# A change to a kernel

A Trainium2 kernel in Tile for eight cores. Each change is traced through the code before it is run; then its result is given, and at the end why.

## The inputs

From the reference program:

~~~python
D_MODEL = 1024
BATCH = 1
SEQ = 2048
DEPTH = 1
D_MIX = 2 * D_MODEL
M_WIDTH = D_MIX // 2
M_HEADS = 4
M_HD = M_WIDTH // M_HEADS
M_CHUNK = 64
CONV_K = 4
A_WIDTH = D_MIX - M_WIDTH
A_HEADS = 8
A_VHD = A_WIDTH // A_HEADS
A_QKD = A_VHD // 2
Q_BLOCK = 128
N_BUCKETS = 32
MAX_DIST = 128
EPS = 1e-6
SPLIT_SIZES = (M_WIDTH, M_WIDTH, M_WIDTH, M_WIDTH, M_WIDTH, M_HEADS, M_HEADS,
               A_WIDTH, A_WIDTH, A_WIDTH, A_WIDTH)
D_IN = 5 * M_WIDTH + 2 * M_HEADS + 4 * A_WIDTH
kernel_name = "hymba_mlstm_diffattn_hybrid"
_drawn_inputs = setup_float32
def setup_float32(seed: int = 0) -> dict:
    key = jax.random.key(0)
    ks = jax.random.split(key, 20)
    f32 = jnp.float32
    nrm = lambda k, s: jax.random.normal(k, s, f32)
    return {
        "x": nrm(ks[0], (BATCH, SEQ, D_MODEL)),
        "c": nrm(ks[1], (BATCH, D_MODEL)),
        "norm_w": 1.0 + 0.02 * nrm(ks[2], (DEPTH, D_MODEL)),
        "w_ada": 0.3 * D_MODEL ** -0.5 * nrm(ks[3], (DEPTH, D_MODEL, 3 * D_MODEL)),
        "b_ada": 0.01 * nrm(ks[4], (DEPTH, 3 * D_MODEL)),
        "w_in": D_MODEL ** -0.5 * nrm(ks[5], (DEPTH, D_MODEL, D_IN)),
        "b_i": 0.1 * nrm(ks[6], (DEPTH, M_HEADS)),
        "b_f": jnp.linspace(3.0, 6.0, M_HEADS, dtype=f32)[None, :] + 0.1 * nrm(ks[7], (DEPTH, M_HEADS)),
        "conv_q_w": CONV_K ** -0.5 * nrm(ks[8], (DEPTH, CONV_K, M_WIDTH)),
        "conv_k_w": CONV_K ** -0.5 * nrm(ks[9], (DEPTH, CONV_K, M_WIDTH)),
        "m_norm_w": 1.0 + 0.02 * nrm(ks[10], (DEPTH, M_WIDTH)),
        "lambda_q1": 0.1 * nrm(ks[11], (DEPTH, A_QKD)),
        "lambda_k1": 0.1 * nrm(ks[12], (DEPTH, A_QKD)),
        "lambda_q2": 0.1 * nrm(ks[13], (DEPTH, A_QKD)),
        "lambda_k2": 0.1 * nrm(ks[14], (DEPTH, A_QKD)),
        "a_norm_w": 1.0 + 0.02 * nrm(ks[15], (DEPTH, A_VHD)),
        "rel_bias": 0.5 * nrm(ks[16], (N_BUCKETS, A_HEADS)),
        "w_out": D_MIX ** -0.5 * nrm(ks[17], (DEPTH, D_MIX, D_MODEL)),
        "final_norm_w": 1.0 + 0.02 * nrm(ks[18], (D_MODEL,)),
    }
def setup_float32(seed=0):
    import zlib
    import numpy as np
    out = dict(_drawn_inputs(seed))
    spreads = {}
    factors = {'norm_w': 8.0,
     'b_ada': 8.0,
     'b_i': 200.0,
     'b_f': 2.739,
     'conv_q_w': 4.28,
     'conv_k_w': 4.174,
     'm_norm_w': 150.683,
     'lambda_q1': 6.966,
     'lambda_k1': 8.0,
     'lambda_q2': 8.0,
     'lambda_k2': 8.0,
     'a_norm_w': 120.134,
     'rel_bias': 5.043,
     'final_norm_w': 25.344}
    for name, (base, spread) in spreads.items():
        noise = np.random.default_rng([zlib.crc32(name.encode()), seed]).standard_normal(out[name].shape)
        drawn = base * np.exp(spread * noise) if base else spread * noise
        out[name] = __import__('jax').numpy.asarray(drawn.astype(out[name].dtype))
    for name, factor in factors.items():
        out[name] = (out[name] * factor).astype(out[name].dtype)
    return out
def setup_inputs():
    return {k: jnp.asarray(v).astype(jnp.bfloat16) for k, v in setup_float32(0).items()}
~~~

## The kernel

This version passes the check below. Parts that the changes do not touch are left out, as marked.

~~~python
import numpy as np
import ml_dtypes
import concourse.bass as bass
from concourse import mybir
from concourse.kernels.custom_comms.mesh import tile_mesh_allgather_device, tile_mesh_alltoall_device
F32 = mybir.dt.float32
BF = mybir.dt.bfloat16
FH = mybir.dt.float16
AF = mybir.ActivationFunctionType
ALU = mybir.AluOpType
AX = mybir.AxisListType
G8 = [list(range(8))]
LN64 = float(np.log(64.0))
def input_shard_spec():
    c8 = ("core_a", "core_b", "hbm")
    h4 = ("core_a", "core_b")
    return {
        "w_ada": (None, None, c8),
        "b_ada": (None, c8),
        "b_i": (None, h4),
        "b_f": (None, h4),
        "conv_q_w": (None, None, c8),
        "conv_k_w": (None, None, c8),
        "rel_bias": (None, c8),
    }
def _consts():
# ... lines 27 to 34 left out
    oh = np.zeros((33, 383), np.float32)
# ... lines 36 to 41 left out
    pair = np.tile(np.eye(64, dtype=np.float32), (2, 2))
    return ident, tri, anti, mask, np.ascontiguousarray(oh[:, ::-1]), pair
def kernel(tc, ins, outs):
# ... lines 45 to 51 left out
    val_d = nc.dram_tensor("val_d", [383], FH, kind="Internal")
# ... lines 53 to 57 left out
    with ExitStack() as es:
        OV = es.enter_context(tc.tile_pool(name="over", bufs=1))
        P = es.enter_context(tc.tile_pool(name="keep", bufs=1))
        R = es.enter_context(tc.tile_pool(name="rot", bufs=2))
        PS = es.enter_context(tc.tile_pool(name="ps", bufs=2, space=bass.MemoryType.PSUM))
        K = 1024
        RB = 56 * K
        RC = 88 * K
        def ov(shape, dt, name, off):
            return OV.tile(shape, dt, name=name, offset=off)
        def sbk():
            return PS.tile([128, 512], F32, name="sbk", tag="sbk", bufs=4)
        def mid():
            return PS.tile([128, 512], F32, name="mid", tag="mid")
        def sm():
            return PS.tile([128, 512], F32, name="sm", tag="sm")
        rows = P.tile([16, 128], BF, name="rows")
# ... lines 75 to 78 left out
        cf = P.tile([128, 384], F32, name="cf")
        nc.scalar.dma_start(out=cf[:], in_=c_f32[:, :])
        identf, tri, pairm = cf[:, 0:128], cf[:, 128:256], cf[:, 256:384]
        bada = P.tile([3, 128], BF, name="bada")
        nc.scalar.dma_start(out=bada[:], in_=ins["b_ada"][0].rearrange("(j p) -> j p", p=128))
        ch = P.tile([128, 256], FH, name="ch")
# ... lines 85 to 87 left out
        def xload(q):
            nc.sync.dma_start(out=xt[q][:], in_=x[512 * q : 512 * q + 512, :].rearrange("(a p) d -> p a d", p=128))
        xload(0)
        neghalf = P.tile([128, 16], F32, name="neghalf")
        nc.gpsimd.memset(neghalf[:], -0.5)
        onesr = P.tile([1, 128], F32, name="onesr")
        nc.gpsimd.memset(onesr[:], 1.0)
        ones2 = P.tile([128, 128], F32, name="ones2")
        nc.gpsimd.memset(ones2[:], 1.0)
        thc = P.tile([8, 128], F32, name="thc")
        nc.scalar.activation(out=thc[:], in_=rows[0:8, :], func=AF.Tanh, scale=0.5)
        sc8 = P.tile([16, 128], F32, name="sc8")
# ... lines 100 to 103 left out
        cT = P.tile([128, 8], FH, name="cT")
        nc.vector.tensor_scalar(out=cT[:], in0=pt[:, 0:8], scalar1=0.5, scalar2=None, op0=ALU.mult)
        nwT = P.tile([128, 8], F32, name="nwT")
        nc.vector.tensor_copy(out=nwT[:], in_=pt[:, 8:16])
        badf = P.tile([3, 128], F32, name="badf")
# ... lines 109 to 111 left out
        bcol = P.tile([128, 3], F32, name="bcol")
# ... lines 113 to 117 left out
        own = P.tile([128, 3], F32, name="own")
# ... lines 119 to 121 left out
        agin = P.tile([3, 128], F32, name="agin")
# ... lines 123 to 128 left out
        md = P.tile([128, 24], F32, name="md")
        nc.vector.tensor_copy(out=md[:], in_=pg[:, 0:24])
        shiftT = md[:, 0:8]
        gT = P.tile([128, 8], F32, name="gT")
# ... lines 133 to 136 left out
        def wload(dst, src, n):
            nc.sync.dma_start(out=w[:, :, dst : dst + n], in_=w_in[:, :, bass.ds(src, n)])
        wload(0, pid * 128, 128)
        wload(128, pid * 128 + 1024, 128)
        cb = P.tile([128, 256], BF, name="cb")
        nc.sync.dma_start(out=cb[:], in_=c_bf[:, :])
        identb, maskb = cb[:, 0:128], cb[:, 128:256]
        cw = P.tile([4, 256], BF, name="cw")
# ... lines 145 to 153 left out
        lamr = P.tile([1, 4, 64], BF, name="lamr")
        for i, k in enumerate(("lambda_q1", "lambda_q2", "lambda_k1", "lambda_k2")):
            nc.sync.dma_start(out=lamr[:, i, :], in_=ins[k][:, :])
        oh = ov([33, 383], F32, "oh", 54 * K + 256)
        nc.sync.dma_start(out=oh[:], in_=c_oh[:, :])
        rbb = P.tile([32, 1], BF, name="rbb")
        nc.sync.dma_start(out=rbb[:], in_=ins["rel_bias"][:, :])
        nwr = P.tile([9, 128], BF, name="nwr")
        nc.sync.dma_start(out=nwr[0:8, :], in_=ins["m_norm_w"][0].rearrange("(k p) -> k p", p=128))
        nc.sync.dma_start(out=nwr[8:9, :], in_=ins["a_norm_w"][:, :])
        gbr = P.tile([1, 2], BF, name="gbr")
# ... lines 165 to 175 left out
        def rstat(q):
            ss = R.tile([128, 4], F32, name="ss")
# ... lines 178 to 184 left out
            rs = R.tile([128, 4], F32, name="rs")
            nc.gpsimd.tensor_scalar(out=ss[:], in0=ss[:], scalar1=1.0 / 1024, scalar2=1e-6, op0=ALU.mult, op1=ALU.add)
            nc.gpsimd.tensor_tensor(out=rs[:], in0=ss[:], in1=neghalf[:, 0:4], op=ALU.pow)
            dg = R.tile([128, 4, 128], FH, name="dgx", bufs=4)
# ... lines 189 to 191 left out
        def hgen(a, b):
            for cch in range(a, b):
                dg = dgs[cch] if cch in dgs else rstat(cch)
                for k in range(8):
                    ph = mid()
                    for t in range(4):
                        nc.tensor.matmul(ph[:, t * 128 : t * 128 + 128], xt[cch][:, t, k * 128 : k * 128 + 128], dg[:, t, :], start=True, stop=True)
                    dst = hT[:, k, cch * 512 : cch * 512 + 512]
                    if k % 2:
                        nc.vector.tensor_scalar(out=dst, in0=ph[:], scalar1=gT[:, k : k + 1], scalar2=shiftT[:, k : k + 1], op0=ALU.mult, op1=ALU.add)
                    else:
                        nc.scalar.activation(out=dst, in_=ph[:], func=AF.Identity, scale=gT[:, k : k + 1], bias=shiftT[:, k : k + 1])
                    yield 512
        qks, vms = {}, {}
        halo = P.tile([128, 2, 4], BF, name="halo")
        nc.gpsimd.memset(halo[:], 0.0)
        aq = P.tile([128, 2048], FH, name="aq")
        kz = [P.tile([128, 2048], FH, name=f"kz{m}") for m in range(2)]
        nc.gpsimd.memset(kz[0][64:128, :], 0.0)
        nc.gpsimd.memset(kz[1][0:64, :], 0.0)
        va = P.tile([128, 16, 128], FH, name="va")
        ga = P.tile([128, 16, 128], BF, name="ga")
        gat = P.tile([128, 16, 2], F32, name="gat")
        stA = P.tile([128, 8, 388], BF, name="stA", tag="stA")
        stB = P.tile([64, 8, 388], BF, name="stB")
        stD = P.tile([64, 8, 388], BF, name="stD")
        stages = {0: stA, 1: stB, 2: stD}
        for t_ in (stA, stB, stD):
            nc.gpsimd.memset(t_[:, :, 257:258], 0.0)
            nc.gpsimd.memset(t_[:, :, 387:388], 0.0)
        ALL = slice(0, 128)
        def dests(c):
            if c < 8:
                return [(ALL, stA, c)]
            st = stB if c < 12 else stD
            return [(slice(64 * h, 64 * h + 64), st, 2 * (c % 4) + h) for h in range(2)]
        dgc = P.tile([128, 8, 128], BF, name="dgc")
        def pgates(a, b):
            for tp in range(a, b):
                yield from pgate(tp)
        def pg_late():
            yield from pgates(4, 8)
            yield from gates()
        def pgate(tp):
# ... lines 236 to 244 left out
            ta = R.tile([128, 2, 128], BF, name="ta")
# ... lines 246 to 249 left out
        def proj(cch):
            tk = slice(cch * 512, cch * 512 + 512)
            qk = OV.tile([128, 4, 512], BF, name="qk", offset=RC, bufs=3)
            own = R.tile([128, 2, 512], BF, name="qko")
            vm = R.tile([128, 4, 129], BF, name="vm", bufs=3)
# ... lines 255 to 257 left out
            def conv(j):
                y = mid()
                for tp in range(4):
                    nc.tensor.matmul(y[:], dgc[:, 4 * j + tp, :], raws[j][:, 1 + tp : 513 + tp], start=(tp == 0), stop=(tp == 3))
                th = R.tile([128, 512], BF, name="cth", bufs=2)
                nc.scalar.activation(out=th[:], in_=y[:], func=AF.Tanh, scale=0.5)
                nc.vector.scalar_tensor_tensor(out=own[:, j, :], in0=th[:], scalar=1.0, in1=y[:], op0=ALU.add, op1=ALU.mult)
            def group(col):
                ph = mid()
                for k in range(8):
                    nc.tensor.matmul(ph[:], w[:, k, col : col + 128], hT[:, k, tk], start=(k == 0), stop=(k == 7))
                    if k % 2 and k < 7:
                        yield 1024
                return ph
            for j in range(2):
                ph = yield from group(j * 128)
                raw = R.tile([128, 516], BF, name="raw", bufs=2)
# ... lines 275 to 291 left out
            def exchange():
                evq = ov([128, 8, 1024], BF, f"evq{cch}", RB)
                tile_mesh_allgather_device(tc, evq[:], own[:].rearrange("p a b -> p (a b)"), "R p f -> S p R f", replica_groups=G8)
                nc.sync.dma_start(out=qk[:].rearrange("p a b -> p (a b)"), in_=evq[:, bass.ds(hid * 2, 2), :].rearrange("p a b -> p (a b)"))
# ... lines 296 to 300 left out
            for t in range(4):
# ... lines 302 to 309 left out
                tz = R.tile([128, 256], BF, name="tz")
                nc.scalar.activation(out=tz[:], in_=pb[:, 128:384], func=AF.Tanh, scale=0.5)
                u = R.tile([128, 128], BF, name="u")
                nc.vector.scalar_tensor_tensor(out=u[:], in0=tz[:, 128:256], scalar=1.0, in1=pb[:, 256:384], op0=ALU.add, op1=ALU.mult)
                for ps_, st, b in dests(tt):
                    nc.vector.scalar_tensor_tensor(out=st[:, b, 258:386], in0=tz[ps_, 0:128], scalar=1.0, in1=u[ps_, :], op0=ALU.add, op1=ALU.mult)
                yield 1024
        def segs_of(qb):
            ke = (qb + 1) * 128
            return [(s0, min(s0 + 512, ke)) for s0 in range(0, ke, 512)]
        def s_unit(qb, st, si, m):
# ... lines 321 to 332 left out
            pp = R.tile([128, 512], FH, name="pp", bufs=16)
# ... lines 334 to 336 left out
        def s_start(qb):
            return {
                "nm": R.tile([128, 2, 4], F32, name="nm", bufs=3),
                "l": R.tile([128, 2, 4], F32, name="l", bufs=3),
                "p": {},
            }
        def s_end(qb, st):
            ns = len(segs_of(qb))
            nm, l = st["nm"], st["l"]
            cf_ = R.tile([128, 2, 4], F32, name="cf_", bufs=3)
            if ns == 1:
                nc.vector.reciprocal(out=cf_[:, :, 0], in_=l[:, :, 0])
                nc.vector.tensor_tensor(out=cf_[:, :, 0], in0=cf_[:, :, 0], in1=lamv[:], op=ALU.mult)
            else:
                mm = R.tile([128, 2], F32, name="mm")
                nc.vector.tensor_reduce(out=mm[:], in_=nm[:, :, 0:ns], axis=AX.X, op=ALU.min)
                ee = R.tile([128, 2, 4], F32, name="ee")
                nc.vector.tensor_tensor(out=ee[:, :, 0:ns], in0=mm[:].unsqueeze(2).to_broadcast([128, 2, ns]), in1=nm[:, :, 0:ns], op=ALU.subtract)
                nc.scalar.activation(out=ee[:, :, 0:ns], in_=ee[:, :, 0:ns], func=AF.Exp)
                nc.vector.tensor_tensor(out=l[:, :, 0:ns], in0=l[:, :, 0:ns], in1=ee[:, :, 0:ns], op=ALU.mult)
                lt = R.tile([128, 2], F32, name="lt")
                nc.vector.tensor_reduce(out=lt[:], in_=l[:, :, 0:ns], axis=AX.X, op=ALU.add)
                nc.vector.reciprocal(out=lt[:], in_=lt[:])
                nc.vector.tensor_tensor(out=lt[:], in0=lt[:], in1=lamv[:], op=ALU.mult)
                nc.vector.tensor_tensor(out=cf_[:, :, 0:ns], in0=ee[:, :, 0:ns], in1=lt[:].unsqueeze(2).to_broadcast([128, 2, ns]), op=ALU.mult)
            dg = R.tile([128, 2, 4, 128], FH, name="dga")
            for m in range(2):
                for si in range(ns):
                    nc.vector.tensor_scalar(out=dg[:, m, si, :], in0=identh, scalar1=cf_[:, m, si : si + 1], scalar2=None, op0=ALU.mult)
            st["dg"] = dg
            st["po"] = None
        def w_unit(qb, st, g):
            s0, s1 = segs_of(qb)[g]
            n = s1 - s0
            pw = mid()
            for i in range(n // 128):
                for m in range(2):
                    nc.tensor.matmul(pw[:, i * 128 : i * 128 + 128], st["p"][m, g][:, i * 128 : i * 128 + 128], st["dg"][:, m, g, :], start=(m == 0), stop=(m == 1))
            wt = R.tile([128, 512], FH, name="wt", bufs=3)
            nc.scalar.copy(out=wt[:, 0:n], in_=pw[:, 0:n])
            st["wt", g] = wt
            return 2 * n
        def av_unit(qb, st, g):
# ... lines 380 to 386 left out
            if s1 == (qb + 1) * 128:
                sq = R.tile([128, 128], BF, name="sqa")
                s2 = R.tile([128, 1], F32, name="s2")
                nc.scalar.activation(out=sq[:], in_=po[:, 0:128], func=AF.Square, accum_out=s2[:])
                for ps_, stg, b in dests(qb):
                    nc.vector.tensor_tensor(out=stg[:, b, 0:128], in0=po[ps_, 0:128], in1=ga[ps_, qb, :], op=ALU.mult)
                    nc.vector.tensor_copy(out=stg[:, b, 386:387], in_=s2[ps_, :])
            return s1 - s0
        LAG = 2
        def attn_all():
            wq, avq, step = [], [], 0
            def pop_w():
                qb, st, g, ready = wq.pop(0)
                avq.append((qb, st, g))
                return w_unit(qb, st, g)
            for qb in range(16):
                st = s_start(qb)
                ns = len(segs_of(qb))
                for si in range(ns):
                    yield s_unit(qb, st, si, 0)
                    if wq and wq[0][3] <= step:
                        yield pop_w()
                    yield s_unit(qb, st, si, 1)
                    if len(avq) > 1 or (avq and not (wq and wq[0][3] <= step)):
                        yield av_unit(*avq.pop(0))
                    step += 1
                s_end(qb, st)
                wq += [(qb, st, g, step + LAG) for g in range(ns)]
                if qb in (3, 7, 11, 13):
                    yield -1
            while wq or avq:
                if wq:
                    yield pop_w()
                if len(avq) > 1 or not wq:
                    yield av_unit(*avq.pop(0))
            yield -1
        gg = {}
        def gates():
            li = P.tile([128, 16], F32, name="li")
            nc.vector.tensor_scalar(out=li[:], in0=gat[:, :, 0], scalar1=sconst[:, 26:27], scalar2=None, op0=ALU.add)
            f = P.tile([128, 16], F32, name="f")
            nc.vector.tensor_scalar(out=f[:], in0=gat[:, :, 1], scalar1=sconst[:, 27:28], scalar2=None, op0=ALU.add)
            e = P.tile([128, 16], F32, name="e")
# ... lines 430 to 432 left out
            lf = P.tile([128, 16], F32, name="lf")
# ... lines 434 to 438 left out
            tot = P.tile([128, 16], F32, name="tot")
            nc.vector.tensor_copy(out=tot[:], in_=pc[:, 16:32])
            inc = P.tile([128, 17], F32, name="inc")
            nc.vector.memset(inc[:, 0:1], 0.0)
            nc.vector.tensor_tensor_scan(out=inc[:, 1:17], data0=ones2[:, 0:16], data1=tot[:], initial=0.0, op0=ALU.mult, op1=ALU.add)
            B = P.tile([128, 16], F32, name="B")
            nc.vector.tensor_tensor(out=B[:], in0=pc[:, 0:16], in1=inc[:, 0:16], op=ALU.add)
            a = P.tile([128, 16], F32, name="a")
# ... lines 447 to 450 left out
            aT = P.tile([16, 128], F32, name="aT")
            nc.vector.tensor_copy(out=aT[:], in_=pa[0:16, 0:128])
            cm = P.tile([16, 128], F32, name="cm")
# ... lines 454 to 457 left out
            cr = P.tile([1, 16], F32, name="cr")
            nc.vector.tensor_copy(out=cr[:], in_=pb_[0:1, 0:16])
            mr = P.tile([1, 17], F32, name="mr")
# ... lines 461 to 465 left out
            mpc = P.tile([16, 1], F32, name="mpc")
            nc.vector.tensor_copy(out=mpc[:], in_=pd[0:16, 0:1])
            Mt = P.tile([128, 128], BF, name="Mt")
            nc.gpsimd.memset(Mt[:], 0.0)
            nc.vector.tensor_scalar(out=Mt[0:16, :], in0=cm[:], scalar1=mpc[:], scalar2=None, op0=ALU.max)
            Mtf = P.tile([16, 128], F32, name="Mtf")
            nc.vector.tensor_copy(out=Mtf[:], in_=Mt[0:16, :])
            mrb = P.tile([1, 17], BF, name="mrb")
            nc.vector.tensor_copy(out=mrb[:], in_=mr[:])
            mrf = P.tile([1, 17], F32, name="mrf")
# ... lines 476 to 480 left out
            Mc = P.tile([128, 33], F32, name="Mc")
            nc.vector.tensor_copy(out=Mc[:], in_=pe_[:, 0:33])
            M, Mp, Me = Mc[:, 0:16], Mc[:, 16:32], Mc[:, 17:33]
            ex = P.tile([128, 4, 16], F32, name="ex")
# ... lines 485 to 489 left out
            ab = P.tile([128, 16], F32, name="ab")
            nc.vector.tensor_scalar(out=ab[:], in0=a[:], scalar1=-LN64, scalar2=None, op0=ALU.add)
            nidb = P.tile([128, 16], BF, name="nidb")
            nc.vector.tensor_scalar(out=nidb[:], in0=identb[:, 0:16], scalar1=-1.0, scalar2=None, op0=ALU.mult)
            gg.update(wq=ex[:, 0, :], dec=ex[:, 1, :], ws=ex[:, 2, :], em=ex[:, 3, :], ab=ab, Mt=Mt, nidb=nidb)
        C = P.tile([128, 258], F32, name="C")
        nc.gpsimd.memset(C[:], 0.0)
        cbf = [None]
        def m_head(c):
# ... lines 499 to 509 left out
            D = R.tile([128, 128], BF, name="D")
            nc.scalar.activation(out=D[:], in_=pd[:, 0:128], func=AF.Exp, bias=gg["ab"][:, c : c + 1])
            W = R.tile([128, 128], BF, name="W")
            nc.vector.tensor_tensor(out=W[:], in0=pd[:, 128:256], in1=D[:], op=ALU.mult)
            kw = None
            if c < 15:
                kw = R.tile([128, 256], BF, name="kw")
                nc.scalar.activation(out=kw[:], in_=pk, func=AF.Copy, scale=gg["ws"][:, c : c + 1])
            return W, kw
        def m_body(c, W, kw):
            tk = slice(c % 4 * 128, c % 4 * 128 + 128)
            qk = [qks[c // 4][:, j, :] for j in range(4)]
            vm = vms[c // 4][:, c % 4, :]
            pn = sm()
            if c:
                for d in range(2):
                    nc.tensor.matmul(pn[:, 129:258], qk[2 * d][:, tk], cbf[0][:, d * 129 : d * 129 + 129], start=(d == 0), stop=(d == 1))
            nc.tensor.matmul(pn[:, 0:129], W[:], vm, start=True, stop=True)
            if c:
                tmp = R.tile([128, 129], F32, name="tmp")
                nc.scalar.activation(out=tmp[:], in_=pn[:, 129:258], func=AF.Copy, scale=gg["wq"][:, c : c + 1])
            for ps_, st, b in dests(c):
                if c:
                    nc.vector.tensor_tensor(out=st[:, b, 128:257], in0=pn[ps_, 0:129], in1=tmp[ps_, :], op=ALU.add)
                else:
                    nc.vector.tensor_copy(out=st[:, b, 128:257], in_=pn[ps_, 0:129])
                den = st[:, b, 256:257]
                nc.vector.scalar_tensor_tensor(out=den, in0=den, scalar=-1.0, in1=den, op0=ALU.mult, op1=ALU.max)
                nc.vector.tensor_tensor(out=den, in0=den, in1=gg["em"][ps_, c : c + 1], op=ALU.max)
        def m_state(c, kw):
            vm = vms[c // 4][:, c % 4, :]
            pC = sm()
            for d in range(2):
                nc.tensor.matmul(pC[:, d * 129 : d * 129 + 129], kw[:, d * 128 : d * 128 + 128], vm, start=True, stop=True)
            nc.vector.scalar_tensor_tensor(out=C[:], in0=C[:], scalar=gg["dec"][:, c : c + 1], in1=pC[:, 0:258], op0=ALU.mult, op1=ALU.add)
            cn = R.tile([128, 258], BF, name="cn")
            nc.scalar.copy(out=cn[:], in_=C[:])
            return cn
        def mlstm4(cch):
            heads = {}
            for c in range(4 * cch, 4 * cch + 5):
                if c < 4 * cch + 4:
                    heads[c] = m_head(c)
                    yield 768
                p = c - 1
                if p >= 4 * cch:
                    W, kw = heads.pop(p)
                    cn = m_state(p, kw) if p < 15 else None
                    yield 258
                    m_body(p, W, kw)
                    cbf[0] = cn
                    yield 387
        gbc, gbc2 = ov([128, 1024], F32, "gbc", 44 * K), ov([128, 512], F32, "gbc2", 52 * K)
        fnw, fnw2 = ov([128, 1024], BF, "fnw", 50 * K), ov([128, 512], BF, "fnw2", 54 * K)
        xrA, xrB = ov([128, 1024], BF, "xrA", 48 * K), ov([128, 512], BF, "xrB", 55 * K)
        xrD = P.tile([128, 512], BF, name="xrD")
        T0 = {0: 0, 1: 1024, 2: 1536}
        acts = {}
        def outconst():
            nc.sync.dma_start(out=fnw[:], in_=ins["final_norm_w"][:].partition_broadcast(128))
            nc.sync.dma_start(out=xrA[:], in_=x[bass.ds(pid * 128, 128), :])
            for pc, xr in ((1, xrB), (2, xrD)):
                for h in range(2):
                    nc.sync.dma_start(out=xr[64 * h : 64 * h + 64, :], in_=x[bass.ds(pid * 64 + T0[pc], 64), 512 * h : 512 * h + 512])
            gcol = md[:, 16:24]
            for hf in range(2):
                pgb = mid()
                for j in range(4):
                    nc.tensor.matmul(pgb[:, j * 128 : j * 128 + 128], gcol[:, 4 * hf + j : 4 * hf + j + 1].to_broadcast([128, 128]), identf, start=True, stop=True)
                nc.vector.tensor_copy(out=gbc[:, hf * 512 : hf * 512 + 512], in_=pgb[:])
                hs, pp_ = slice(hf * 512, hf * 512 + 512), slice(64 * hf, 64 * hf + 64)
                nc.vector.tensor_copy(out=gbc2[pp_, :], in_=gbc[pp_, hs])
                nc.vector.tensor_copy(out=fnw2[pp_, :], in_=fnw[pp_, hs])
        def a2a(pc):
            T = 64 if pc else 128
            act = ov([T, 8, 388], BF, f"act{pc}", RC + 8 * K)
            tile_mesh_alltoall_device(tc, act[:], stages[pc][:], replica_groups=G8)
            acts[pc] = act
        def outp(pc):
            T = 64 if pc else 128
            act = acts[pc]
            num, den, gmv = act[:, :, 128:256], act[:, 0:8:2, 256], act[:, :, 258:386]
            ssq = act[:, :, 386]
            v = R.tile([T, 12], F32, name=f"v{T}")
            nc.vector.tensor_scalar(out=v[:, 4:12], in0=ssq, scalar1=1.0 / 128, scalar2=1e-6, op0=ALU.mult, op1=ALU.add)
            bst = R.tile([T, 8, 6], F32, name=f"bst{T}")
            mv = R.tile([T, 4, 2], F32, name=f"mv{T}")
            for b in range(8):
                nc.vector.bn_stats(out=bst[:, b, :], in_=num[:, b, :])
            for h in range(4):
                nc.vector.bn_aggr(out=mv[:, h, :], in_=bst[:, 2 * h : 2 * h + 2, :])
            d2 = R.tile([T, 4], F32, name=f"d2{T}")
            nc.vector.tensor_tensor(out=d2[:], in0=den, in1=den, op=ALU.mult)
            nc.vector.scalar_tensor_tensor(out=v[:, 0:4], in0=d2[:], scalar=1e-6, in1=mv[:, :, 1], op0=ALU.mult, op1=ALU.add)
            rr = R.tile([T, 12], F32, name=f"rr{T}")
            nc.gpsimd.tensor_tensor(out=rr[:], in0=v[:], in1=neghalf[0:T, 0:12], op=ALU.pow)
            aT_ = ov([128, 16, T], BF, f"aT{pc}", 32 * K)
            for b in range(8):
                nc.scalar.activation(out=act[:, b, 0:128], in_=act[:, b, 0:128], func=AF.Copy, scale=rr[:, 4 + b : 5 + b])
            for h in range(4):
                nc.vector.tensor_scalar(out=num[:, 2 * h : 2 * h + 2, :], in0=num[:, 2 * h : 2 * h + 2, :], scalar1=mv[:, h, 0:1], scalar2=rr[:, h : h + 1], op0=ALU.subtract, op1=ALU.mult)
                nc.vector.tensor_tensor(out=num[:, 2 * h : 2 * h + 2, :], in0=num[:, 2 * h : 2 * h + 2, :], in1=gmv[:, 2 * h : 2 * h + 2, :], op=ALU.mult)
            yield 1
            for g in (1, 0):
                pk = PS.tile([128, 8, T], BF, name="pk2", tag="mid")
                for j in range(8):
                    nc.tensor.transpose(pk[:, j, :], act[:, j, 128 - 128 * g : 256 - 128 * g], identb[0:T, 0:T])
                    if j == 3:
                        yield 512
                if g:
                    nc.scalar.activation(out=aT_[:, 8:16, :], in_=pk[:], func=AF.Copy, scale=wsc[:, 8:9])
                else:
                    nc.vector.tensor_tensor(out=aT_[:, 0:8, :], in0=pk[:], in1=wsc[:, 0:8].unsqueeze(2).to_broadcast([128, 8, T]), op=ALU.mult)
                yield 512
            order = list(range(8, 16)) + list(range(8))
            zs = R.tile([128, 2], F32, name="zs")
            if T == 128:
                z = ov([128, 1024], F32, f"z{pc}", 36 * K)
                for hf in range(2):
                    py = mid()
                    hs = slice(hf * 512, hf * 512 + 512)
                    for i, kt in enumerate(order):
                        nc.tensor.matmul(py[:], aT_[:, kt, :], (wom if kt < 8 else woa)[:, kt % 8, hs], start=(i == 0), stop=(i == 15))
                        if i % 2:
                            yield 1024
                    nc.vector.tensor_tensor(out=z[:, hs], in0=py[:], in1=gbc[:, hs], op=ALU.mult)
                    nc.vector.tensor_tensor(out=z[:, hs], in0=z[:, hs], in1=xrA[:, hs], op=ALU.add)
                zj = ov([128, 1024], BF, f"zj{pc}", 42 * K)
                nc.scalar.activation(out=zj[:], in_=z[:], func=AF.Square, accum_out=zs[:, 0:1])
                tot = zs[:, 0:1]
            else:
                z = ov([128, 512], F32, f"z{pc}", 36 * K)
                py = mid()
                for i, kt in enumerate(order):
                    for hf in range(2):
                        nc.tensor.matmul(py[64 * hf : 64 * hf + 64, :], aT_[:, kt, :], (wom if kt < 8 else woa)[:, kt % 8, hf * 512 : hf * 512 + 512], start=(i == 0), stop=(i == 15))
                    if i % 2:
                        yield 1024
                nc.vector.tensor_tensor(out=z[:], in0=py[:], in1=gbc2[:], op=ALU.mult)
                nc.vector.tensor_tensor(out=z[:], in0=z[:], in1=(xrB if pc == 1 else xrD)[:], op=ALU.add)
                zj = ov([128, 512], BF, f"zj{pc}", 42 * K)
                nc.scalar.activation(out=zj[:], in_=z[:], func=AF.Square, accum_out=zs[:, 0:1])
                pz = sm()
                nc.tensor.matmul(pz[:, 0:1], pairm, zs[:, 0:1], start=True, stop=True)
                tot = pz[:, 0:1]
            nc.vector.tensor_scalar(out=zs[:, 1:2], in0=tot, scalar1=1.0 / 1024, scalar2=1e-6, op0=ALU.mult, op1=ALU.add)
            zr = R.tile([128, 1], F32, name="zr")
            nc.gpsimd.tensor_tensor(out=zr[:], in0=zs[:, 1:2], in1=neghalf[:, 0:1], op=ALU.pow)
            zo = ov([T, 1024], BF, f"zo{pc}", 40 * K)
            if T == 128:
                nc.vector.scalar_tensor_tensor(out=zo[:], in0=z[:], scalar=zr[:], in1=fnw[:], op0=ALU.mult, op1=ALU.mult)
            else:
                for hf in range(2):
# ... lines 663 to 666 left out
            nc.sync.dma_start(out=out[0, T0[pc] : T0[pc] + 8 * T, :].rearrange("(r p) d -> p r d", p=T), in_=ev[:])
        def run(streams):
            live = [[g, tot, 0] for g, tot in streams]
            while live:
                it = min(live, key=lambda v: v[2] / v[1])
                c = next(it[0], None)
                if c is None or c < 0:
                    live.remove(it)
                else:
                    it[2] += c
        def chain(*gs):
            for g in gs:
                yield from g
        def a2a_gen(pc):
            a2a(pc)
            yield 1
        def outconst_gen():
            outconst()
            yield 1024
        run([(hgen(0, 1), 1)])
        sconst = P.tile([128, 28], F32, name="sconst")
        def conv_consts():
            pcb = PS.tile([128, 1024], BF, name="pcb", tag="sm")
            for j in range(2):
                nc.tensor.transpose(pcb[:, 4 * j : 4 * j + 4], cw[:, 128 * j : 128 * j + 128], identb[0:4, 0:4])
            nc.vector.tensor_copy(out=sconst[:, 0:8], in_=pcb[:, 0:8])
            for i in range(8):
                nc.vector.tensor_scalar(out=dgc[:, i, :], in0=identb, scalar1=sconst[:, i : i + 1], scalar2=None, op0=ALU.mult)
# ... lines 695 to 698 left out
        nwf = P.tile([9, 128], F32, name="nwf")
        nc.vector.tensor_copy(out=nwf[:], in_=nwr[:])
        nc.tensor.transpose(pcw[:, 16:25], nwf[:], identf[0:9, 0:9])
        lp = P.tile([1, 2, 64], F32, name="lp")
        nc.vector.tensor_tensor(out=lp[:], in0=lamr[:, 0:2, :], in1=lamr[:, 2:4, :], op=ALU.mult)
        ls = P.tile([1, 8], F32, name="ls")
# ... lines 705 to 711 left out
        lamv = P.tile([128, 2], F32, name="lamv")
        nc.vector.memset(lamv[:], 1.0)
        nc.vector.tensor_copy(out=lamv[:, 1:2], in_=sconst[:, 25:26])
        rbx = P.tile([33, 1], F32, name="rbx")
# ... lines 716 to 719 left out
        vrow = P.tile([1, 383], FH, name="vrow")
        nc.vector.tensor_copy(out=vrow[:], in_=pv[0:1, 0:383])
        nc.scalar.dma_start(out=val_d[:].unsqueeze(0), in_=vrow[:])
        bt = P.tile([128, 256], FH, name="bt")
        nc.scalar.dma_start(out=bt[:], in_=bass.AP(val_d, 0, [[1, 128], [1, 256]]))
        wsc = P.tile([128, 9], F32, name="wsc")
# ... lines 726 to 731 left out
        late[0]()
        att = attn_all()
        cost = [5 * 128 * (qb + 1) + 512 for qb in range(16)]
        atot = [sum(cost[a:b]) for a, b in ((0, 4), (4, 8), (8, 12), (12, 14), (14, 16))]
        run([(att, atot[0]), (chain(hgen(2, 4), pgates(0, 8), gates()), 40000), (proj(1), 39000)])
        woa = ov([128, 8, 1024], BF, "woa", RB + 16 * K)
        w_out = ins["w_out"][0].rearrange("(k p) n -> p k n", p=128)
        nc.sync.dma_start(out=woa[:], in_=w_out[:, 8:16, :])
        run([(att, atot[1]), (chain(mlstm4(0), mlstm4(1)), 11400), (proj(2), 39000)])
        run([(att, atot[2]), (mlstm4(2), 5700), (proj(3), 39000)])
        wom = ov([128, 8, 1024], BF, "wom", RB)
        nc.sync.dma_start(out=wom[:], in_=w_out[:, 0:8, :])
        a2a(0)
        run([(att, atot[3]), (mlstm4(3), 4500), (chain(outconst_gen(), outp(0)), 20000)])
        a2a(1)
        run([(att, atot[4]), (outp(1), 9500)])
        a2a(2)
        run([(outp(2), 1)])
~~~

## The check

Each version is built for the chip and then run in the instruction-level simulator with its race detector on. The run must end, and the outputs must be finite and agree with the reference within bounds. A version can fail by a data race, a semaphore race, a deadlock, NaN or inf, wrong values, a read of memory that it has not written, or a refusal by the build. The simulator fills memory that was never written with NaN and refuses most reads of bytes that still belong to an earlier tile. Tile gives a tile its slot at its first write; tiles of one tag take their slots in the order in which the code first writes them, while other ready work may be reordered; a deadlock over slots is found when the kernel is built.

## Change 1, to the kernel above

~~~diff
--- before.py
+++ after.py
@@ -61,8 +61,8 @@
         R = es.enter_context(tc.tile_pool(name="rot", bufs=2))
         PS = es.enter_context(tc.tile_pool(name="ps", bufs=2, space=bass.MemoryType.PSUM))
         K = 1024
-        RB = 56 * K
-        RC = 88 * K
+        RB = 56 * K + 512
+        RC = 88 * K + 512
         def ov(shape, dt, name, off):
             return OV.tile(shape, dt, name=name, offset=off)
         def sbk():
@@ -154,7 +154,7 @@
         lamr = P.tile([1, 4, 64], BF, name="lamr")
         for i, k in enumerate(("lambda_q1", "lambda_q2", "lambda_k1", "lambda_k2")):
             nc.sync.dma_start(out=lamr[:, i, :], in_=ins[k][:, :])
-        oh = ov([33, 383], F32, "oh", 54 * K + 256)
+        oh = ov([33, 383], F32, "oh", 54 * K)
         nc.sync.dma_start(out=oh[:], in_=c_oh[:, :])
         rbb = P.tile([32, 1], BF, name="rbb")
         nc.sync.dma_start(out=rbb[:], in_=ins["rel_bias"][:, :])
@@ -212,19 +212,16 @@
         va = P.tile([128, 16, 128], FH, name="va")
         ga = P.tile([128, 16, 128], BF, name="ga")
         gat = P.tile([128, 16, 2], F32, name="gat")
-        stA = P.tile([128, 8, 388], BF, name="stA", tag="stA")
-        stB = P.tile([64, 8, 388], BF, name="stB")
-        stD = P.tile([64, 8, 388], BF, name="stD")
-        stages = {0: stA, 1: stB, 2: stD}
-        for t_ in (stA, stB, stD):
-            nc.gpsimd.memset(t_[:, :, 257:258], 0.0)
-            nc.gpsimd.memset(t_[:, :, 387:388], 0.0)
-        ALL = slice(0, 128)
+        TP = {0: 128, 1: 64, 2: 64}
+        stm = {pc: P.tile([TP[pc], 8, 258], BF, name=f"stm{pc}") for pc in range(3)}
+        sta = {pc: P.tile([TP[pc], 8, 130], BF, name=f"sta{pc}") for pc in range(3)}
+        for pc in range(3):
+            nc.gpsimd.memset(stm[pc][:, :, 129:130], 0.0)
+            nc.gpsimd.memset(sta[pc][:, :, 129:130], 0.0)
         def dests(c):
             if c < 8:
-                return [(ALL, stA, c)]
-            st = stB if c < 12 else stD
-            return [(slice(64 * h, 64 * h + 64), st, 2 * (c % 4) + h) for h in range(2)]
+                return [(slice(0, 128), 0, c)]
+            return [(slice(64 * h, 64 * h + 64), 1 if c < 12 else 2, 2 * (c % 4) + h) for h in range(2)]
         dgc = P.tile([128, 8, 128], BF, name="dgc")
         def pgates(a, b):
             for tp in range(a, b):
@@ -311,8 +308,8 @@
                 nc.scalar.activation(out=tz[:], in_=pb[:, 128:384], func=AF.Tanh, scale=0.5)
                 u = R.tile([128, 128], BF, name="u")
                 nc.vector.scalar_tensor_tensor(out=u[:], in0=tz[:, 128:256], scalar=1.0, in1=pb[:, 256:384], op0=ALU.add, op1=ALU.mult)
-                for ps_, st, b in dests(tt):
-                    nc.vector.scalar_tensor_tensor(out=st[:, b, 258:386], in0=tz[ps_, 0:128], scalar=1.0, in1=u[ps_, :], op0=ALU.add, op1=ALU.mult)
+                for ps_, pc, b in dests(tt):
+                    nc.vector.scalar_tensor_tensor(out=stm[pc][:, b, 130:258], in0=tz[ps_, 0:128], scalar=1.0, in1=u[ps_, :], op0=ALU.add, op1=ALU.mult)
                 yield 1024
         def segs_of(qb):
             ke = (qb + 1) * 128
@@ -388,11 +385,12 @@
                 sq = R.tile([128, 128], BF, name="sqa")
                 s2 = R.tile([128, 1], F32, name="s2")
                 nc.scalar.activation(out=sq[:], in_=po[:, 0:128], func=AF.Square, accum_out=s2[:])
-                for ps_, stg, b in dests(qb):
-                    nc.vector.tensor_tensor(out=stg[:, b, 0:128], in0=po[ps_, 0:128], in1=ga[ps_, qb, :], op=ALU.mult)
-                    nc.vector.tensor_copy(out=stg[:, b, 386:387], in_=s2[ps_, :])
+                for ps_, pc, b in dests(qb):
+                    nc.vector.tensor_tensor(out=sta[pc][:, b, 0:128], in0=po[ps_, 0:128], in1=ga[ps_, qb, :], op=ALU.mult)
+                    nc.vector.tensor_copy(out=sta[pc][:, b, 128:129], in_=s2[ps_, :])
             return s1 - s0
         LAG = 2
+        hooks = {}
         def attn_all():
             wq, avq, step = [], [], 0
             def pop_w():
@@ -412,7 +410,9 @@
                     step += 1
                 s_end(qb, st)
                 wq += [(qb, st, g, step + LAG) for g in range(ns)]
-                if qb in (3, 7, 11, 13):
+                if qb in hooks:
+                    hooks[qb]()
+                if qb in (3, 7, 11):
                     yield -1
             while wq or avq:
                 if wq:
@@ -528,12 +528,13 @@
             if c:
                 tmp = R.tile([128, 129], F32, name="tmp")
                 nc.scalar.activation(out=tmp[:], in_=pn[:, 129:258], func=AF.Copy, scale=gg["wq"][:, c : c + 1])
-            for ps_, st, b in dests(c):
+            for ps_, pc, b in dests(c):
+                st = stm[pc]
                 if c:
-                    nc.vector.tensor_tensor(out=st[:, b, 128:257], in0=pn[ps_, 0:129], in1=tmp[ps_, :], op=ALU.add)
+                    nc.vector.tensor_tensor(out=st[:, b, 0:129], in0=pn[ps_, 0:129], in1=tmp[ps_, :], op=ALU.add)
                 else:
-                    nc.vector.tensor_copy(out=st[:, b, 128:257], in_=pn[ps_, 0:129])
-                den = st[:, b, 256:257]
+                    nc.vector.tensor_copy(out=st[:, b, 0:129], in_=pn[ps_, 0:129])
+                den = st[:, b, 128:129]
                 nc.vector.scalar_tensor_tensor(out=den, in0=den, scalar=-1.0, in1=den, op0=ALU.mult, op1=ALU.max)
                 nc.vector.tensor_tensor(out=den, in0=den, in1=gg["em"][ps_, c : c + 1], op=ALU.max)
         def m_state(c, kw):
@@ -559,11 +560,12 @@
                     m_body(p, W, kw)
                     cbf[0] = cn
                     yield 387
-        gbc, gbc2 = ov([128, 1024], F32, "gbc", 44 * K), ov([128, 512], F32, "gbc2", 52 * K)
-        fnw, fnw2 = ov([128, 1024], BF, "fnw", 50 * K), ov([128, 512], BF, "fnw2", 54 * K)
-        xrA, xrB = ov([128, 1024], BF, "xrA", 48 * K), ov([128, 512], BF, "xrB", 55 * K)
+        gbc, gbc2 = ov([128, 1024], F32, "gbc", 44 * K), ov([128, 512], F32, "gbc2", RC + 6 * K)
+        fnw, fnw2 = ov([128, 1024], BF, "fnw", RC + 4 * K), ov([128, 512], BF, "fnw2", RC + 8 * K)
+        xrA, xrB = ov([128, 1024], BF, "xrA", 48 * K), ov([128, 512], BF, "xrB", RC + 9 * K)
         xrD = P.tile([128, 512], BF, name="xrD")
         T0 = {0: 0, 1: 1024, 2: 1536}
+        AOFF = {0: 50 * K + 256, 1: RC + 10 * K, 2: 50 * K + 256}
         acts = {}
         def outconst():
             nc.sync.dma_start(out=fnw[:], in_=ins["final_norm_w"][:].partition_broadcast(128))
@@ -580,47 +582,100 @@
                 hs, pp_ = slice(hf * 512, hf * 512 + 512), slice(64 * hf, 64 * hf + 64)
                 nc.vector.tensor_copy(out=gbc2[pp_, :], in_=gbc[pp_, hs])
                 nc.vector.tensor_copy(out=fnw2[pp_, :], in_=fnw[pp_, hs])
+        def a2a_m(pc):
+            T = TP[pc]
+            actm = ov([T, 8, 258], BF, f"actm{pc}", AOFF[pc])
+            tile_mesh_alltoall_device(tc, actm[:], stm[pc][:], replica_groups=G8)
+            acts[pc, "m"] = actm
+        def a2a_a(pc):
+            T = TP[pc]
+            acta = ov([T, 8, 130], BF, f"acta{pc}", AOFF[pc] + 4128)
+            tile_mesh_alltoall_device(tc, acta[:], sta[pc][:], replica_groups=G8)
+            acts[pc, "a"] = acta
         def a2a(pc):
-            T = 64 if pc else 128
-            act = ov([T, 8, 388], BF, f"act{pc}", RC + 8 * K)
-            tile_mesh_alltoall_device(tc, act[:], stages[pc][:], replica_groups=G8)
-            acts[pc] = act
-        def outp(pc):
-            T = 64 if pc else 128
-            act = acts[pc]
-            num, den, gmv = act[:, :, 128:256], act[:, 0:8:2, 256], act[:, :, 258:386]
-            ssq = act[:, :, 386]
-            v = R.tile([T, 12], F32, name=f"v{T}")
-            nc.vector.tensor_scalar(out=v[:, 4:12], in0=ssq, scalar1=1.0 / 128, scalar2=1e-6, op0=ALU.mult, op1=ALU.add)
+            a2a_m(pc)
+            a2a_a(pc)
+        def rsqrt(out_, in_):
+            nc.scalar.activation(out=out_, in_=in_, func=AF.Ln)
+            nc.scalar.activation(out=out_, in_=out_, func=AF.Exp, scale=-0.5)
+        def out_m(pc):
+            T, act = TP[pc], acts[pc, "m"]
+            num, den, gmv = act[:, :, 0:128], act[:, 0:8:2, 128], act[:, :, 130:258]
             bst = R.tile([T, 8, 6], F32, name=f"bst{T}")
             mv = R.tile([T, 4, 2], F32, name=f"mv{T}")
             for b in range(8):
                 nc.vector.bn_stats(out=bst[:, b, :], in_=num[:, b, :])
             for h in range(4):
                 nc.vector.bn_aggr(out=mv[:, h, :], in_=bst[:, 2 * h : 2 * h + 2, :])
-            d2 = R.tile([T, 4], F32, name=f"d2{T}")
-            nc.vector.tensor_tensor(out=d2[:], in0=den, in1=den, op=ALU.mult)
-            nc.vector.scalar_tensor_tensor(out=v[:, 0:4], in0=d2[:], scalar=1e-6, in1=mv[:, :, 1], op0=ALU.mult, op1=ALU.add)
-            rr = R.tile([T, 12], F32, name=f"rr{T}")
-            nc.gpsimd.tensor_tensor(out=rr[:], in0=v[:], in1=neghalf[0:T, 0:12], op=ALU.pow)
-            aT_ = ov([128, 16, T], BF, f"aT{pc}", 32 * K)
+            v = R.tile([T, 4], F32, name=f"v{T}")
+            nc.vector.tensor_tensor(out=v[:], in0=den, in1=den, op=ALU.mult)
+            nc.vector.scalar_tensor_tensor(out=v[:], in0=v[:], scalar=1e-6, in1=mv[:, :, 1], op0=ALU.mult, op1=ALU.add)
+            rr = R.tile([T, 4], F32, name=f"rr{T}")
+            rsqrt(rr[:], v[:])
+            for h in range(4):
+                nb = num[:, 2 * h : 2 * h + 2, :]
+                nc.vector.tensor_scalar(out=nb, in0=nb, scalar1=mv[:, h, 0:1], scalar2=rr[:, h : h + 1], op0=ALU.subtract, op1=ALU.mult)
+                nc.vector.tensor_tensor(out=nb, in0=nb, in1=gmv[:, 2 * h : 2 * h + 2, :], op=ALU.mult)
+            yield 1
+            aT_ = ov([128, 8, T], BF, f"aTm{pc}", 32 * K)
+            pk = PS.tile([128, 8, T], BF, name="pk2", tag="mid")
+            for j in range(8):
+                nc.tensor.transpose(pk[:, j, :], num[:, j, :], identb[0:T, 0:T])
+                if j == 3:
+                    yield 512
+            nc.vector.tensor_tensor(out=aT_[:], in0=pk[:], in1=wsc[:, 0:8].unsqueeze(2).to_broadcast([128, 8, T]), op=ALU.mult)
+            acts[pc, "mT"] = aT_
+            yield 512
+        def out_a(pc):
+            T, act = TP[pc], acts[pc, "a"]
+            va_ = R.tile([T, 8], F32, name=f"va{T}")
+            nc.vector.tensor_scalar(out=va_[:], in0=act[:, :, 128], scalar1=1.0 / 128, scalar2=1e-6, op0=ALU.mult, op1=ALU.add)
+            rsqrt(va_[:], va_[:])
             for b in range(8):
-                nc.scalar.activation(out=act[:, b, 0:128], in_=act[:, b, 0:128], func=AF.Copy, scale=rr[:, 4 + b : 5 + b])
-            for h in range(4):
-                nc.vector.tensor_scalar(out=num[:, 2 * h : 2 * h + 2, :], in0=num[:, 2 * h : 2 * h + 2, :], scalar1=mv[:, h, 0:1], scalar2=rr[:, h : h + 1], op0=ALU.subtract, op1=ALU.mult)
-                nc.vector.tensor_tensor(out=num[:, 2 * h : 2 * h + 2, :], in0=num[:, 2 * h : 2 * h + 2, :], in1=gmv[:, 2 * h : 2 * h + 2, :], op=ALU.mult)
+                ab = act[:, b, 0:128]
+                if b % 2:
+                    nc.scalar.activation(out=ab, in_=ab, func=AF.Copy, scale=va_[:, b : b + 1])
+                else:
+                    nc.vector.tensor_scalar(out=ab, in0=ab, scalar1=va_[:, b : b + 1], scalar2=None, op0=ALU.mult)
             yield 1
-            for g in (1, 0):
-                pk = PS.tile([128, 8, T], BF, name="pk2", tag="mid")
-                for j in range(8):
-                    nc.tensor.transpose(pk[:, j, :], act[:, j, 128 - 128 * g : 256 - 128 * g], identb[0:T, 0:T])
-                    if j == 3:
-                        yield 512
-                if g:
-                    nc.scalar.activation(out=aT_[:, 8:16, :], in_=pk[:], func=AF.Copy, scale=wsc[:, 8:9])
-                else:
-                    nc.vector.tensor_tensor(out=aT_[:, 0:8, :], in0=pk[:], in1=wsc[:, 0:8].unsqueeze(2).to_broadcast([128, 8, T]), op=ALU.mult)
-                yield 512
+            aT_ = ov([128, 8, T], BF, f"aTa{pc}", 34 * K)
+            pk = PS.tile([128, 8, T], BF, name="pk2", tag="mid")
+            for j in range(8):
+                nc.tensor.transpose(pk[:, j, :], act[:, j, 0:128], identb[0:T, 0:T])
+                if j == 3:
+                    yield 512
+            nc.scalar.activation(out=aT_[:], in_=pk[:], func=AF.Copy, scale=wsc[:, 8:9])
+            acts[pc, "aT"] = aT_
+            yield 512
+        def py_mm(pc, py, part, first, last):
+            T = TP[pc]
+            aT_, wx = (acts[pc, "mT"], wom) if part == "m" else (acts[pc, "aT"], woa)
+            for kt in range(8):
+                for hf in range(2):
+                    nc.tensor.matmul(py[64 * hf : 64 * hf + 64, :], aT_[:, kt, :], wx[:, kt, hf * 512 : hf * 512 + 512], start=(first and kt == 0), stop=(last and kt == 7))
+                if kt % 2:
+                    yield 1024
+        pys = {}
+        def out_m2():
+            yield from out_m(2)
+            pys[2] = sm()
+            yield from py_mm(2, pys[2], "m", True, False)
+        def out_a2():
+            yield from out_a(2)
+            yield from py_mm(2, pys[2], "a", False, True)
+            yield from out_z(2, pys[2])
+        def outp(pc):
+            yield from out_m(pc)
+            yield from out_a(pc)
+            if pc == 0:
+                yield from out_z(0, None)
+            else:
+                py = mid()
+                yield from py_mm(pc, py, "m", True, False)
+                yield from py_mm(pc, py, "a", False, True)
+                yield from out_z(pc, py)
+        def out_z(pc, py):
+            T = TP[pc]
             order = list(range(8, 16)) + list(range(8))
             zs = R.tile([128, 2], F32, name="zs")
             if T == 128:
@@ -629,7 +684,8 @@
                     py = mid()
                     hs = slice(hf * 512, hf * 512 + 512)
                     for i, kt in enumerate(order):
-                        nc.tensor.matmul(py[:], aT_[:, kt, :], (wom if kt < 8 else woa)[:, kt % 8, hs], start=(i == 0), stop=(i == 15))
+                        aT_, wx = (acts[pc, "mT"], wom) if kt < 8 else (acts[pc, "aT"], woa)
+                        nc.tensor.matmul(py[:], aT_[:, kt % 8, :], wx[:, kt % 8, hs], start=(i == 0), stop=(i == 15))
                         if i % 2:
                             yield 1024
                     nc.vector.tensor_tensor(out=z[:, hs], in0=py[:], in1=gbc[:, hs], op=ALU.mult)
@@ -639,12 +695,6 @@
                 tot = zs[:, 0:1]
             else:
                 z = ov([128, 512], F32, f"z{pc}", 36 * K)
-                py = mid()
-                for i, kt in enumerate(order):
-                    for hf in range(2):
-                        nc.tensor.matmul(py[64 * hf : 64 * hf + 64, :], aT_[:, kt, :], (wom if kt < 8 else woa)[:, kt % 8, hf * 512 : hf * 512 + 512], start=(i == 0), stop=(i == 15))
-                    if i % 2:
-                        yield 1024
                 nc.vector.tensor_tensor(out=z[:], in0=py[:], in1=gbc2[:], op=ALU.mult)
                 nc.vector.tensor_tensor(out=z[:], in0=z[:], in1=(xrB if pc == 1 else xrD)[:], op=ALU.add)
                 zj = ov([128, 512], BF, f"zj{pc}", 42 * K)
@@ -654,7 +704,7 @@
                 tot = pz[:, 0:1]
             nc.vector.tensor_scalar(out=zs[:, 1:2], in0=tot, scalar1=1.0 / 1024, scalar2=1e-6, op0=ALU.mult, op1=ALU.add)
             zr = R.tile([128, 1], F32, name="zr")
-            nc.gpsimd.tensor_tensor(out=zr[:], in0=zs[:, 1:2], in1=neghalf[:, 0:1], op=ALU.pow)
+            rsqrt(zr[:], zs[:, 1:2])
             zo = ov([T, 1024], BF, f"zo{pc}", 40 * K)
             if T == 128:
                 nc.vector.scalar_tensor_tensor(out=zo[:], in0=z[:], scalar=zr[:], in1=fnw[:], op0=ALU.mult, op1=ALU.mult)
@@ -732,18 +782,20 @@
         late[0]()
         att = attn_all()
         cost = [5 * 128 * (qb + 1) + 512 for qb in range(16)]
-        atot = [sum(cost[a:b]) for a, b in ((0, 4), (4, 8), (8, 12), (12, 14), (14, 16))]
+        atot = [sum(cost[a:b]) for a, b in ((0, 4), (4, 8), (8, 12), (12, 16))]
         run([(att, atot[0]), (chain(hgen(2, 4), pgates(0, 8), gates()), 40000), (proj(1), 39000)])
         woa = ov([128, 8, 1024], BF, "woa", RB + 16 * K)
         w_out = ins["w_out"][0].rearrange("(k p) n -> p k n", p=128)
         nc.sync.dma_start(out=woa[:], in_=w_out[:, 8:16, :])
         run([(att, atot[1]), (chain(mlstm4(0), mlstm4(1)), 11400), (proj(2), 39000)])
+        hooks[9] = lambda: a2a(0)
+        hooks[13] = lambda: a2a(1)
         run([(att, atot[2]), (mlstm4(2), 5700), (proj(3), 39000)])
         wom = ov([128, 8, 1024], BF, "wom", RB)
         nc.sync.dma_start(out=wom[:], in_=w_out[:, 0:8, :])
-        a2a(0)
-        run([(att, atot[3]), (mlstm4(3), 4500), (chain(outconst_gen(), outp(0)), 20000)])
-        a2a(1)
-        run([(att, atot[4]), (outp(1), 9500)])
-        a2a(2)
-        run([(outp(2), 1)])
+        def a2a_m2():
+            a2a_m(2)
+            yield 1
+        run([(att, atot[3]), (chain(mlstm4(3), a2a_m2()), 10000), (chain(outconst_gen(), outp(0), outp(1), out_m2()), 36500)])
+        a2a_a(2)
+        run([(out_a2(), 1)])
~~~

### Trace

1. Hunks, in order.
 - `RB`, `RC` each up 512 bytes; `oh` down 256 bytes.
 - `stA/stB/stD` [T,8,388] become `stm` [T,8,258] and `sta` [T,8,130]; `dests` returns a piece number.
 - `proj`, `av_unit`, `m_body` write new columns of the two.
 - `hooks` runs a2a calls inside `attn_all`; the `yield -1` at qb 13 goes.
 - `gbc2`, `fnw`, `fnw2`, `xrB` move to RC+4K..RC+10K; `AOFF` places the received tiles.
 - Each all-to-all is split in two; `outp` splits into `out_m`, `out_a`, `py_mm`, `out_z`; `pow` gives way to Ln and Exp on ScalarE; `pys[2]`, tag `sm`, stays open between calls.
 - The last three runs become one, plus a tail.

2. Staging columns. Per block, `stm` gets 0:129 from `m_body`, 129 from the memset and 130:258 from `proj`; `sta` gets 0:128, 128 and 129. Piece 0 has b = 0..7; pieces 1 and 2 have b = 2*(c%4)+h, again 0..7. Readers take `num` 0:128, `den` 0:8:2 at 128, `gmv` 130:258 and ssq at 128: same columns. Every byte is written.

3. Does `a2a(0)` at qb 9 come after every piece 0 write? `proj(0)`, `proj(1)` and `mlstm4(0)`, `mlstm4(1)` have ended before run 3. The attention part needs the queues by hand. Steps per block are 1 for qb 0..3, 2 for 4..7, 3 for 8..11, 4 for 12..15, so qb 7 ends at step count 12 and its two units are ready at 14. At most one w pop and one av happen per step.
 - Steps 3..6 do qb 0..3, w and av together.
 - Step 8 pops 4g0 (no av, as 4g1 is ready); step 9 pops 4g1, av 4g0; step 10 pops 5g0, av 4g1.
 - Step 14 pops 7g0, av 6g1; step 15 pops 7g1, av 7g0.
 - At step 16, 8g0 is ready only at 17, so av 7g1 runs.
 qb 9 covers steps 15..17 and the hook follows `s_end(9)`. The last piece 0 write is traced one step earlier, at 16.

4. The same for `hooks[13]`: step 17 pops 8g0, 18 pops 8g1 with av 8g0, then one each. Step 28 pops 11g2, av 11g1. At 29, 12g0 is not ready until 30, so av 11g2 runs. qb 13 covers 28..31, and the hook comes after. `proj(2)` and `mlstm4(2)` ended in earlier runs.

5. Are the `acts` keys there when read? `acts[0,*]` comes from run 3. For piece 1, the output stream yields 1024 + 1025 + 1025 + 16384 = 19458 of 36500 before `out_m(1)`, ratio 0.533. That call happens only when attention is at 0.533 of 39168 or more, about 20880. Attention's visible columns up to the hook: s units at n each 6912, w 6912, av 3456, sum 17280; the 512 per block in `cost` makes 18304. `s_unit`'s return is left out, but it would have to exceed n by over 220 per unit to break this. The cost formula 5*128*(qb+1)+512 fits the smaller figure.
 For piece 2, `mlstm4(3)` yields 4*768 + 4*645 = 5652 of 10000, then `a2a_m(2)` at 0.565. `out_m2` begins at 29700/36500 = 0.814, later. `a2a_a(2)` is after the run, with all av units drained by the final loop.

6. Memory. `actm` is 8*258*2 = 4128 bytes, `acta` 2080. From 50K+256 = 51456 they end at 57664; RB is 57856. `w`'s line is left out; nine 128-column groups and two gate columns, 1154*8*2 = 18464 bytes, from 32K would end at 50K+32, below 51456, so `a2a(0)` during `proj(3)` would not touch it. `evq` fills RB..RB+16K and `woa` RB+16K..RB+32K, which is RC. `oh` ends at 54K+1532 and is read long before.
 `aTm` 32K..34K, `aTa` 34K..36K, `z` 36K..40K, `zo` 40K..42K, `zj` 42K..44K, `gbc` 44K..48K, `xrA` 48K..50K: disjoint.

7. Do the RC tiles hit live `qk`? Three 4K slots cover RC..RC+12K. `fnw` and `gbc2` sit on slot 1, `fnw2`, `xrB` and the start of piece 1 on slot 2. In rotation `proj(3)` uses slot 0; slots 1 and 2 were last read by `mlstm4(1)` and `mlstm4(2)`, traced earlier. If `proj(3)` instead held slot 1, `fnw` would merely be ordered behind `mlstm4(3)`, which needs nothing from `outconst`.
 `actm2` reuses piece 0's bytes: `out_a(0)` is traced by ratio 0.084, long before 0.565. The old received tile ended RC+8K+6208, the new one at RC+10K+6208, 2560 bytes more with RC's shift. The whole total cannot be formed because of omitted tiles.

8. Can `pys[2]` in `sm` (2 buffers) deadlock? Its first matmul falls at 30725/36500 = 0.842, attention near 32970, about step 37 or 38. Its release needs `out_a2`, hence `sta[2]`, hence av of qb 14 and 15. `po`'s tag is left out; suppose `sm`. Then `po` of 13 is open, and 14 and 15 still come (av 14g0 at step 39). Slots come from a pool of free ones, so 13, 14 and 15 pass through the other slot one after another, each released by its final reads. `mlstm4(3)`'s `sm` users ended by 0.565, and `pz` of piece 1 was read before `out_m2`. `pz` of piece 2 is written when `po` is finished. No cycle follows, though a strict ring would give one: `po` of 15 would wait for `pys[2]`.
 `pys[2]`'s first matmul waits for `a2a_m(2)`, which needs `stm[2]`, not a later `po`.

9. Accumulation. `py_mm` starts at kt 0 of "m" for partitions 0..63 and 64..127 and stops at kt 7 of "a". The Trainium skill's PSUM page says `first_mm` clears the bits per bank and written quadrant, so the two halves do not disturb each other, and no other tile shares that bank while it is held. `mid` holds `py` of piece 1 beside transient `pw`, and `pk` is released before `py`.

10. Rsqrt. exp(-0.5 ln v) is v^-0.5 for v > 0; v is a variance plus 1e-6 den², or a mean square plus 1e-6. Operands are fp32 SBUF on ScalarE, in place element for element. The skill's activation page puts exp's error near 165 ULP, about 2e-5 relative, well under bf16 rounding. How Ln behaves for extreme arguments, where `den` is huge, the Trainium skill does not say; results there are tiny anyway.

11. Removed pieces: no explicit wait goes with `pow` or the old stages. `neghalf` is still read by `rstat`. The new `pc` loop variables are local to their functions. `va128` and `va64` are names in pool `rot`, separate from `va` in `keep`.

12. Weighing: nothing printed fails. The riskiest access is the a2a read of `sta[0]` at the qb 9 hook, closed by av 7g1 at step 16; next is `pys[2]` held over two more `po` tiles, closed by free-slot allocation. Left over are the unseen `s_unit` return and the space total. The forecast is that the version passes.

Verdict before the run: it passes the check (chance of passing: 75 in 100).

### Result

The version passed the check.

## Why change 1 passed

A near version read memory that it had not written, or went out of bounds:

~~~text
concourse.bass_interp.WorkerFailure: Worker process crashed during simulation: 1 (exit code 1)
Worker 1 raised RuntimeError: Attempt to read data for sbuf tensor sta1_252 (id: 49) accessed memory that's partially uninitialized
~~~

From that version to this one:

~~~diff
--- before.py
+++ after.py
@@ -790,5 +790,5 @@
         run([(att, atot[1]), (chain(mlstm4(0), mlstm4(1)), 11400), (proj(2), 39000)])
         hooks[9] = lambda: a2a(0)
-        hooks[12] = lambda: a2a(1)
+        hooks[13] = lambda: a2a(1)
         run([(att, atot[2]), (mlstm4(2), 5700), (proj(3), 39000)])
         wom = ov([128, 8, 1024], BF, "wom", RB)
~~~

The split exchange is safe only if every `sta` block is written before its all-to-all is traced. The easiest place to break this is `hooks[13] = lambda: a2a(1)`. It runs inside `attn_all`, where the queues make `av_unit` lag the scores by `LAG = 2` steps plus a backlog.

Blocks 8 to 11 fill `sta[1]`, and block 11 writes b = 6 and 7 only when its last segment meets `if s1 == (qb + 1) * 128`. Block 12 covers steps 24 to 27. At step 27 the queues pop 11g1 and run av 11g0; av 11g1 follows at step 28 and av 11g2 at step 29. Block 13 covers steps 28 to 31, so a hook after it is traced two steps clear.

In the near version the hook stood at 12, with two of block 11's three segments still to come. Columns 0:129 of b = 6 and 7 were then unwritten; only column 129 had its memset. The message names `sta1_252` as "partially uninitialized", which fits.

The deciding rule is Tile's, which finds an instruction's dependencies from the accesses already traced: a read traced before its writer gets no dependency on it. The refusal of such a read is the message's.

For `sta[0]`, av 7g1 runs at step 16 and the hook at 9 follows step 17. `stm[1]` is complete earlier: `proj(2)` and `mlstm4(2)` ended in previous runs.

On a chip. No chip run of this version is shown, and a pass in the simulator leaves that open.

The trace in hindsight. The forecast was right. Step 4 decided it: 11g2 is popped at 28 and its av runs at 29, before the hook after step 31; the recount agrees, as do step 3's 16 against 17, step 5's 19458, 17280 and 20880, and step 8's 30725. The near message bears out the lag.

Step 5 rested partly on the unseen return of `s_unit`, step 6 on a guessed width for `w`, and step 8 on a supposed tag for `po`. The pass settles that the build found slots without deadlock and that the space fits; it does not show which tag `po` has or whether a strict ring would have locked. Step 10's doubt about Ln at extreme arguments is settled only for these inputs in the simulator.

To carry over. When a collective is moved into a software-pipelined loop that writes its source, run the lagging queue by hand to the step of the last producer, and compare that step with the one after which the hook is traced.
